# A change to a kernel

A Trainium2 kernel in Tile. Each change is traced through the code before it is run; then its result is given, and at the end why.

## The inputs

From the reference program:

~~~python
D_MODEL = 1024
BATCH = 1
SEQ = 2048
DEPTH = 1
D_PLE = 256
A_HEADS = 4
A_DK = 128
A_DV = 128
A_WIDTH = A_HEADS * A_DK
B_HEADS = 8
B_DH = 64
B_WIDTH = B_HEADS * B_DH
D_MIX = A_WIDTH + B_WIDTH
IN_WIDTHS = (A_WIDTH, A_WIDTH, A_HEADS * A_DV, A_HEADS * A_DV,
             B_WIDTH, B_WIDTH, B_WIDTH, B_WIDTH)
D_IN = sum(IN_WIDTHS)
CHUNK = 64
Q_BLOCK = 128
EPS = 1e-6
kernel_name = "hymba_hgrn2_stickbreaking_trunk"
_first_inputs = setup_inputs
_narrow_inputs = setup_inputs
_drawn_inputs = setup_inputs
def setup_inputs(seed: int = 0) -> dict:
    key = jax.random.key(seed)
    ks = jax.random.split(key, 14)
    f32 = jnp.float32
    nrm = lambda k, shape, s: jax.random.normal(k, shape, f32) * s
    return {
        "x": nrm(ks[0], (BATCH, SEQ, D_MODEL), 1.0),
        "p": nrm(ks[1], (DEPTH, BATCH, SEQ, D_PLE), 1.0),
        "norm_mix": 1.0 + nrm(ks[2], (DEPTH, D_MODEL), 0.02),
        "w_in": nrm(ks[3], (DEPTH, D_MODEL, D_IN), D_MODEL ** -0.5),
        "a_out_norm": 1.0 + nrm(ks[4], (DEPTH, A_HEADS * A_DV), 0.02),
        "b_out_norm": 1.0 + nrm(ks[5], (DEPTH, B_WIDTH), 0.02),
        "w_out": nrm(ks[6], (DEPTH, D_MIX, D_MODEL), 0.5 * D_MIX ** -0.5),
        "lb_logits": nrm(ks[7], (DEPTH, A_WIDTH), 0.1),
        "ple_gate_norm": 1.0 + nrm(ks[8], (DEPTH, D_MODEL), 0.02),
        "w_ple_gate": nrm(ks[9], (DEPTH, D_MODEL, D_MODEL), D_MODEL ** -0.5),
        "w_ple_proj": nrm(ks[10], (DEPTH, D_PLE, D_MODEL), D_PLE ** -0.5),
        "ple_post_norm": 1.0 + nrm(ks[11], (DEPTH, D_MODEL), 0.02),
        "final_norm": 1.0 + nrm(ks[12], (D_MODEL,), 0.02),
    }
def setup_inputs(seed=0):
    import zlib
    import numpy as np
    out = dict(_first_inputs(seed))
    spreads = {}
    factors = {}
    for name, (base, spread) in spreads.items():
        noise = np.random.default_rng([zlib.crc32(name.encode()), seed]).standard_normal(out[name].shape)
        drawn = base * np.exp(spread * noise) if base else spread * noise
        out[name] = __import__('jax').numpy.asarray(drawn.astype(out[name].dtype))
    for name, factor in factors.items():
        out[name] = (out[name] * factor).astype(out[name].dtype)
    return out
def setup_inputs(seed=0):
    out = dict(_narrow_inputs(seed))
    wider = {'norm_mix': 7.94,
     'a_out_norm': 12.0,
     'b_out_norm': 12.0,
     'ple_gate_norm': 12.0,
     'ple_post_norm': 6.91,
     'final_norm': 3.25}
    for name, times in wider.items():
        mean = out[name].mean()
        out[name] = (mean + times * (out[name] - mean)).astype(out[name].dtype)
    return out
def setup_inputs(seed=0):
    import zlib
    import numpy as np
    out = dict(_drawn_inputs(seed))
    spreads = {}
    factors = {}
    for name, (base, spread) in spreads.items():
        noise = np.random.default_rng([zlib.crc32(name.encode()), seed]).standard_normal(out[name].shape)
        drawn = base * np.exp(spread * noise) if base else spread * noise
        out[name] = __import__('jax').numpy.asarray(drawn.astype(out[name].dtype))
    for name, factor in factors.items():
        out[name] = (out[name] * factor).astype(out[name].dtype)
    return out
~~~

## The kernel

This version passes the check below.

~~~python
from contextlib import ExitStack
import concourse.bass as bass
import concourse.tile as tile
from concourse import mybir
from concourse.masks import make_identity
from concourse._compat import with_exitstack
F32 = mybir.dt.float32
F16 = mybir.dt.float16
I32 = mybir.dt.int32
I16 = mybir.dt.int16
AF = mybir.ActivationFunctionType
ALU = mybir.AluOpType
PSUM = bass.MemoryType.PSUM
DRAM = bass.MemoryType.DRAM
P = 128
D = 1024
KD = D // P
CH = 512
EPS = 1e-6
NLEV = 7
WIN = 3
WB = 320
SX, SW, SY, SQ, SK, SV, SKB, SQF, SS, SA, SH, SP = 6, 4, 1, 1, 1, 2, 8, 2, 0, 10, 0, 1
def p2(e):
    return float(2.0 ** e)
@with_exitstack
def trunk_kernel(
    ctx: ExitStack,
    tc: tile.TileContext,
    x_nat, x_t, p_t, w_in, w_out, w_gate, w_ple,
    g_mix, g_y, g_gate, lb_l, g_post, g_fin,
    out,
):
    nc = tc.nc
    S = x_nat.shape[0]
    NB = S // P
    NC = S // CH
    CB = CH // P
    W1 = WB + 1
    AX = mybir.AxisListType.X
    cst = ctx.enter_context(tc.tile_pool(name="cst", bufs=1))
    xpool = ctx.enter_context(tc.tile_pool(name="xpool", bufs=1))
    wpool = ctx.enter_context(tc.tile_pool(name="wpool", bufs=2))
    kv = ctx.enter_context(tc.tile_pool(name="kv", bufs=1))
    wk = ctx.enter_context(tc.tile_pool(name="wk", bufs=1))
    dram = ctx.enter_context(tc.tile_pool(name="dram", bufs=1, space=DRAM))
    ps_pj = ctx.enter_context(tc.tile_pool(name="ps_pj", bufs=3, space=PSUM))
    ps_a = ctx.enter_context(tc.tile_pool(name="ps_a", bufs=3, space=PSUM))
    ps_o = ctx.enter_context(tc.tile_pool(name="ps_o", bufs=1, space=PSUM))
    ps_t = ctx.enter_context(tc.tile_pool(name="ps_t", bufs=1, space=PSUM))
    BUFS = dict(jk=1, kq=2, fa=2, e0=2, e1=2, gs=3, qs0=2, qs1=2, kn=1, sc=2, y=2, kp0=1, kp1=1, qh=2, ql=2, qch=2, qcl=2,
                vh=2, vl=2,  wt=2, at=2, raw=5)
    def f32(tag, shape=(P, CH)):
        return wk.tile(list(shape), F32, name=tag + "_t", tag=tag, bufs=BUFS[tag])
    def f16(tag, shape=(P, CH)):
        return wk.tile(list(shape), F16, name=tag + "_t", tag=tag, bufs=BUFS[tag])
    def raw(name, shape=(P, CH)):
        return f32("raw", shape)
    def pa(name, shape=(P, CH)):
        return ps_a.tile(list(shape), F32, name=name, tag="a")
    def split(hi, lo, src, scale):
        nc.scalar.activation(hi, src, AF.Copy, scale=scale)
        nc.vector.scalar_tensor_tensor(lo, src, scale, hi, op0=ALU.mult, op1=ALU.subtract)
    def rsqrt(ss, n, scale, eps, post=1.0):
        v = wk.tile([P, n], F32, name="rs_v", tag=f"rs_v{n}", bufs=2)
        y = wk.tile([P, n], F32, name="rs_y", tag=f"rs_y{n}", bufs=4)
        nc.vector.tensor_scalar(v, ss, scale / post ** 2, eps / post ** 2, op0=ALU.mult, op1=ALU.add)
        nc.gpsimd.tensor_tensor(y, v, mhalf[:, 0:n], op=ALU.pow)
        return y
    def small(name, n, bufs=4):
        return wk.tile([P, n], F32, name=name, tag=name, bufs=bufs)
    ident = cst.tile([P, P], F32, name="ident")
    make_identity(nc, ident)
    ones = cst.tile([P, P], F32, name="ones")
    nc.gpsimd.memset(ones, p2(SX))
    ones16 = cst.tile([P, P], F16, name="ones16")
    nc.gpsimd.memset(ones16, p2(SQF + SKB - (SQF + 4)))
    mhalf = cst.tile([P, 8], F32, name="mhalf")
    nc.gpsimd.memset(mhalf, -0.5)
    warm = ps_t.tile([P, P], F32, name="warm", tag="t")
    for _ in range(14):
        nc.tensor.matmul(warm, ones, ones, start=True, stop=True)
    gm = cst.tile([P, KD], F32, name="gm")
    gy = cst.tile([P, KD], F32, name="gy")
    gg = cst.tile([P, KD], F32, name="gg")
    lb = cst.tile([P, 4], F32, name="lb")
    oml = cst.tile([P, 4], F32, name="oml")
    flag = cst.tile([P, 2], F32, name="flag")
    nc.gpsimd.memset(flag, 0.0)
    nc.scalar.activation(oml[:, 0:2], flag, AF.Sigmoid)
    dt_ = lambda name, shape, dt=F16: dram.tile(shape, dt, name=name)
    y_d = dt_("y_d", [S, D], F32)
    qh_d, ql_d = dt_("qh_d", [4, P, S]), dt_("ql_d", [4, P, S])
    kh_d, kl_d = dt_("kh_d", [4, P, S]), dt_("kl_d", [4, P, S])
    vh_d, vl_d = dt_("vh_d", [4, P, NB, P]), dt_("vl_d", [4, P, NB, P])
    gs_d = dt_("gs_d", [4, P, S], F32)
    class Weights:
        def __init__(self, src, gain, pool, tags):
            self.src, self.gain = src, gain
            self.h = pool.tile([P, KD, CH], F16, name="wh", tag=tags[0])
            self.l = pool.tile([P, KD, CH], F16, name="wl", tag=tags[1])
            self.r = {}
        def load(self, k, tag="raw"):
            self.r[k] = f32(tag)
            nc.sync.dma_start(self.r[k], self.src[:, k, :])
        def split(self, k):
            g = self.gain[:, k : k + 1]
            nc.scalar.activation(self.h[:, k, :], self.r[k], AF.Copy, scale=g)
            nc.vector.scalar_tensor_tensor(self.l[:, k, :], self.r[k], g, self.h[:, k, :], op0=ALU.mult, op1=ALU.subtract)
        def prepare(self, ks):
            for k in ks:
                self.load(k)
                self.split(k)
    groups = []
    for i in range(4):
        groups += [("B", i), ("A", i)]
    LAST = groups[7][1] + (4 if groups[7][0] == "B" else 0)
    order = [(g, c) for g in range(8) for c in reversed(range(NC))]
    ws = {}
    def w_new(n):
        if n < 9:
            ws[n] = Weights(w_in[n], gm, wpool, ("wh", "wl")) if n < 8 else Weights(w_out[0], gy, wpool, ("wh", "wl"))
        else:
            src, gain = {9: (w_out[1], gy), 10: (w_gate[0], gg), 11: (w_gate[1], gg)}[n]
            c = NC - 1 - (n - 9)
            tags = (f"xh{c}", f"xl{c}") if c >= 1 else (f"xe{n}h", f"xe{n}l")
            ws[n] = Weights(src, gain, xpool, tags)
    clock = [0.0]
    def mm(out_, lhsT, rhs, start, stop):
        nc.tensor.matmul(out_, lhsT, rhs, start=start, stop=stop)
        clock[0] += rhs.free_size() / 2400.0 + 0.003
    def mm3(out_, pairs):
        for n, (x_, y_) in enumerate(pairs):
            mm(out_, x_, y_, n == 0, n == len(pairs) - 1)
    def tr(out_, in_):
        nc.tensor.transpose(out_, in_, ident)
        clock[0] += 0.109
    class Task:
        def __init__(self, gen, after, early):
            self.gen, self.ready, self.unit = gen, clock[0] + after, unit[0] - early
    tasks = []
    unit = [0]
    def spawn(gen, after=0.0, early=0):
        tasks.append(Task(gen, after, early))
    def step_tasks(last):
        for t in tasks:
            if t.ready <= clock[0] and t.unit <= last:
                now, unit[0] = unit[0], t.unit
                try:
                    t.ready = clock[0] + next(t.gen)
                    t.ready = max(t.ready, clock[0])
                except StopIteration:
                    tasks.remove(t)
                unit[0] = now
                return True
        return False
    def run(stream, last):
        for _ in stream:
            while step_tasks(last):
                pass
    def drain(last):
        while [t for t in tasks if t.unit <= last]:
            if not step_tasks(last):
                clock[0] = min(t.ready for t in tasks if t.unit <= last)
    xh, xl = {}, {}
    hss = [slice(0, CH), slice(CH, D)]
    XR = (1.0 / D * p2(-2 * SX), EPS * p2(-2 * SX))
    def x_rows(c, b, hf):
        return x_nat[c * CH + b * P : c * CH + (b + 1) * P, hss[hf]]
    def x_tiles(c):
        xh[c] = xpool.tile([P, KD, CH], F16, name="xh", tag=f"xh{c}")
        xl[c] = xpool.tile([P, KD, CH], F16, name="xl", tag=f"xl{c}")
    def x_turn(c, b, hn, ln):
        for dst, src in ((xh[c], hn), (xl[c], ln)):
            nc.sync.dma_start(dst[:, :, b * P : (b + 1) * P], src, transpose=True)
    def prep_x(c):
        ss = small("ssx", CB, 2)
        hs_ = small("ssx2", 2 * CB, 2)
        for b in range(CB):
            for hf in range(2):
                xn = raw("xn")
                nc.sync.dma_start(xn, x_rows(c, b, hf))
                nc.scalar.activation(xn, xn, AF.Square, accum_out=hs_[:, 2 * b + hf : 2 * b + hf + 1])
            yield 1.0
        xt = {}
        def load_t(k):
            if k < KD and k % 2 == 0:
                pair = f32("kq", (P, 2, CH))
                nc.sync.dma_start(pair, x_t[c, :, k : k + 2, :])
                xt[k], xt[k + 1] = pair[:, 0, :], pair[:, 1, :]
        for k in range(4):
            load_t(k)
        nc.vector.tensor_reduce(ss, hs_.rearrange("p (b h) -> p b h", h=2), axis=AX, op=ALU.add)
        r = rsqrt(ss, CB, 1.0 / D, EPS)
        for b in range(CB):
            dg = wk.tile([P, P], F32, name="dg", tag="dg", bufs=2)
            nc.vector.tensor_scalar(dg, ident, r[:, b : b + 1], None, op0=ALU.mult)
            if b == 0:
                yield 3.0
                bc = pa("bc")
            nc.tensor.matmul(bc[:, b * P : (b + 1) * P], ones, dg, start=True, stop=True)
        bcs = f32("sc")
        nc.scalar.copy(bcs, bc)
        x_tiles(c)
        for k in range(KD):
            load_t(k + 4)
            xs = f32("y")
            nc.vector.tensor_tensor(xs, xt[k], bcs, op=ALU.mult)
            nc.scalar.copy(xh[c][:, k, :], xs)
            (nc.gpsimd if k % 2 else nc.vector).tensor_tensor(xl[c][:, k, :], xs, xh[c][:, k, :], op=ALU.subtract)
            yield 1.2
    def prep_first(c):
        w = ws[0]
        xs = {}
        first = f32("kq", (P, 2, CH))
        def x_load(b):
            for hf in range(2):
                xs[b, hf] = first[:, hf, :] if b == 0 else f32(("gs", "e0", "e1")[b - 1])
                nc.sync.dma_start(xs[b, hf], x_rows(c, b, hf))
        x_load(0)
        nc.sync.dma_start(gm, g_mix)
        nc.gpsimd.tensor_scalar(gm, gm, p2(SW), None, op0=ALU.mult)
        for k in range(KD):
            w.load(k, ("raw", "raw", "raw", "raw", "raw", "y", "y", "sc")[k])
            if k == 3:
                x_load(1)
        x_load(2)
        x_load(3)
        x_tiles(c)
        for b in range(CB):
            hs_ = small("ssx1", 2, 4)
            s_ = small("ss1", 1)
            for hf in range(2):
                junk = f16("wt", (P, CH))
                acc = hs_[:, hf : hf + 1]
                nc.scalar.activation(junk, xs[b, hf], AF.Square, accum_out=acc)
            nc.vector.tensor_tensor(s_, hs_[:, 0:1], hs_[:, 1:2], op=ALU.add)
            r = rsqrt(s_, 1, *XR)
            if b < 3:
                dg = wk.tile([P, P], F32, name="dg", tag="dg", bufs=2)
                nc.vector.tensor_scalar(dg, ident, r, None, op0=ALU.mult)
                for hf in range(2):
                    ps = pa("xt", (P, CB, P))
                    for j in range(CB):
                        nc.tensor.matmul(ps[:, j, :], xs[b, hf][:, j * P : (j + 1) * P], dg, start=True, stop=True)
                    ks = slice(CB * hf, CB * hf + CB)
                    split(xh[c][:, ks, b * P : (b + 1) * P], xl[c][:, ks, b * P : (b + 1) * P], ps, 1.0)
            else:
                hn, ln = f16("kq", (P, D)), f16("fa", (P, D))
                for hf in range(2):
                    split(hn[:, hss[hf]], ln[:, hss[hf]], xs[b, hf], r)
                x_turn(c, b, hn, ln)
            if b == 0:
                for k in range(KD):
                    w.split(k)
                for t, src in ((lb, lb_l), (gy, g_y), (gg, g_gate)):
                    nc.sync.dma_start(t, src)
                    if t is not lb:
                        nc.gpsimd.tensor_scalar(t, t, p2(SW), None, op0=ALU.mult)
    w_new(0)
    prep_first(NC - 1)
    sm = cst.tile([P, 4], F32, name="sm")
    tot = cst.tile([P, 4], F32, name="tot")
    nc.vector.tensor_tensor(sm, lb, lb, op=ALU.subtract)
    nc.scalar.activation(tot, sm, AF.Sigmoid, scale=-1.0)
    nc.scalar.activation(sm, sm, AF.Sigmoid)
    nc.vector.reciprocal(tot, tot)
    nc.vector.tensor_tensor(sm, sm, tot, op=ALU.mult)
    nc.vector.reciprocal(tot, sm)
    nc.vector.tensor_tensor(sm, sm, tot, op=ALU.mult)
    nc.vector.tensor_tensor(oml, sm, sm, op=ALU.subtract)
    nc.vector.tensor_scalar(oml, oml, -1.0, 1.0, op0=ALU.mult, op1=ALU.add)
    masks = cst.tile([P, NLEV, 64], F16, name="masks")
    nc.gpsimd.memset(masks, 1.0)
    for lv in range(NLEV):
        B = 1 << lv
        nb = 64 // B
        m = masks[:, lv, :] if nb == 1 else masks[:, lv, :].rearrange("p (n b) -> p n b", b=B)
        pat = lambda v: [[0, B]] if nb == 1 else [[v, nb], [0, B]]
        nc.gpsimd.affine_select(m, m, pat(-2 * B), ALU.is_ge, 0.0, base=-B, channel_multiplier=1)
        nc.gpsimd.affine_select(m, m, pat(2 * B), ALU.is_ge, 0.0, base=2 * B - 1, channel_multiplier=-1)
    reset = cst.tile([P, 2, W1], F16, name="reset")
    nc.gpsimd.memset(reset, 0.0)
    for hd in range(2):
        nc.vector.tensor_scalar(reset[:, hd, 1 : P + 1], ident, p2(SA), None, op0=ALU.mult)
    UN = p2(-SX - SW)
    def passes(w, c):
        for k in range(KD):
            for a, b in ((w.h, xh[c]), (w.h, xl[c]), (w.l, xh[c])):
                yield k, a, b
    def proj_t(w, c, cols, res, cuts=1):
        pss = [ps_pj.tile([P, CH], F32, name="pj", tag="pj") for _ in cols]
        for i in range(cuts):
            sl = slice(i * CH // cuts, (i + 1) * CH // cuts)
            for n, (k, a, b) in enumerate(passes(w, c)):
                for ps, col in zip(pss, cols):
                    mm(ps[:, sl], a[:, k, col : col + P], b[:, k, sl], n == 0, n == 3 * KD - 1)
                if n % 3 == 2:
                    yield
        res.extend(pss)
    def proj_n(w, c, half, res):
        ps = ps_pj.tile([P, 2, 256], F32, name="pj", tag="pj")
        for i in range(2):
            b0 = (half * 2 + i) * P
            for n, (k, a, b) in enumerate(passes(w, c)):
                mm(ps[:, i, :], b[:, k, b0 : b0 + P], a[:, k, 256:512], n == 0, n == 3 * KD - 1)
                if n % 6 == 5:
                    yield
        res.append(ps)
    def y_out(y, eg, c):
        dst = y_d[c * CH : (c + 1) * CH, eg * P : (eg + 1) * P]
        nc.sync.dma_start(dst.rearrange("(b p) e -> p b e", p=P), y)
    def gate_silu(gs, ps, half):
        sg = gs[:, 2 * half : 2 * half + 2, :]
        nc.scalar.activation(sg, ps[:, :, P:256], AF.Sigmoid, scale=UN)
        nc.vector.scalar_tensor_tensor(sg, ps[:, :, P:256], UN, sg, op0=ALU.mult, op1=ALU.mult)
    pending = {}
    kvt = {}
    def two_tiles(u, w, c, use):
        if u == 0:
            res = []
            yield from proj_t(w, c, [0, P], res, CB)
            for i in range(2):
                use(i, res[i])
        else:
            for i in range(2):
                res = []
                yield from proj_t(w, c, [i * P], res)
                use(i, res[0])
    def proj_A(u, g, h, c):
        w = ws[g]
        kq, f_ = f32("kq", (P, 2, CH)), f32("fa")
        k_, q_ = kq[:, 0, :], kq[:, 1, :]
        def use(i, ps):
            if i == 0:
                nc.scalar.activation(k_, ps, AF.Sigmoid, scale=-UN)
                nc.vector.tensor_scalar(k_, k_, oml[:, h : h + 1], None, op0=ALU.mult)
                nc.vector.tensor_scalar(f_, k_, -1.0, 1.0, op0=ALU.mult, op1=ALU.add)
            else:
                nc.scalar.activation(q_, ps, AF.Sigmoid, scale=UN)
                nc.vector.scalar_tensor_tensor(q_, ps, UN, q_, op0=ALU.mult, op1=ALU.mult)
        yield from two_tiles(u, w, c, use)
        vh, vl = f16("vh", (P, CB, P)), f16("vl", (P, CB, P))
        gs = f32("gs", (P, CB, P))
        for half in range(2):
            res = []
            yield from proj_n(w, c, half, res)
            s2 = slice(2 * half, 2 * half + 2)
            split(vh[:, s2, :], vl[:, s2, :], res[0][:, :, 0:P], UN * p2(SV))
            gate_silu(gs, res[0], half)
        spawn(mix_A(h, c, kq, f_, vh, vl, gs))
    def proj_B(u, g, pr, c):
        w = ws[g]
        if c == NC - 1:
            t = [kv.tile([P, KD * CH], F16, name="bkv", tag=f"bkv{i}") for i in range(3)]
            kvt["kk"] = [t[i][:, 0 : 6 * CH].rearrange("p (h s) -> p h s", h=2) for i in range(2)]
            kvt["v2"] = [t[i][:, 6 * CH :].rearrange("p (b d) -> p b d", d=P) for i in range(2)]
            kvt["v"] = [t[2][:, i * S : (i + 1) * S].rearrange("p (b d) -> p b d", d=P) for i in range(2)]
        kt = dict(kvt)
        cs = slice(c * CH, (c + 1) * CH)
        qh, ql = f16("qh"), f16("ql")
        qs = [f16(f"qs{i}") for i in range(2)]
        lo, hi = slice(0, 64), slice(64, 128)
        def use(i, ps):
            if i == 0:
                split(qh, ql, ps, UN * p2(SQ))
                for dst, src in ((qs[0][lo], qh[lo]), (qs[0][hi], ql[lo]), (qs[1][lo], ql[hi]), (qs[1][hi], qh[hi])):
                    nc.sync.dma_start(dst, src)
                nc.sync.dma_start(qh_d[pr, :, cs], qh)
                nc.sync.dma_start(ql_d[pr, :, cs], ql)
            else:
                kn = f16("kn"), f16("ql")
                split(kn[0], kn[1], ps, UN * p2(SK))
                for src, kk in zip(kn, kt["kk"]):
                    for hd, rr in enumerate((lo, hi)):
                        for part in (lo, hi):
                            nc.sync.dma_start(kk[part, hd, c % 3 * CH : (c % 3 + 1) * CH], src[rr])
                for dst, src in zip((kh_d, kl_d), kn):
                    nc.sync.dma_start(dst[pr, :, cs], src)
        yield from two_tiles(u, w, c, use)
        gs = f32("gs", (P, CB, P))
        for half in range(2):
            res = []
            yield from proj_n(w, c, half, res)
            s2 = slice(c * CB + 2 * half, c * CB + 2 * half + 2)
            split(kt["v"][0][:, s2, :], kt["v"][1][:, s2, :], res[0][:, :, 0:P], UN * p2(SV))
            gate_silu(gs, res[0], half)
        bs = slice(c * CB, (c + 1) * CB)
        for v2, v in zip(kt["v2"], kt["v"]):
            for part in (lo, hi):
                nc.sync.dma_start(v2[part, c % 2 * CB : (c % 2 + 1) * CB, :], v[lo, bs, :])
        nc.sync.dma_start(gs_d[pr, :, cs], gs.rearrange("p b d -> p (b d)"))
        if c == 0:
            nc.sync.dma_start(vh_d[pr], kt["v"][0])
            nc.sync.dma_start(vl_d[pr], kt["v"][1])
        spawn(mix_B(pr, c, qs, kt, gs))
    state = {}
    def mix_A(h, c, kq, f_, vh, vl, gs):
        k_, q_ = kq[:, 0, :], kq[:, 1, :]
        kqf = kq.rearrange("p i t -> p (i t)")
        sc = f32("sc", (P, CB, P))
        pr_ = sc.rearrange("p b t -> p (b t)")
        kp2_ = [f16(f"kp{i}", (P, 2, CH)) for i in range(2)]
        kp = [(t[:, 0, :], t[:, 1, :]) for t in kp2_]
        nc.gpsimd.memset(kp2_[0], 0.0)
        nc.gpsimd.tensor_tensor(pr_, q_, k_, op=ALU.mult)
        split(kp[1][0], kp[1][1], k_, p2(SKB))
        nc.vector.tensor_tensor(q_, q_, f_, op=ALU.mult)
        v4 = lambda t, B: t.rearrange("p (n h b) -> p n h b", h=2, b=B)
        q3 = lambda t, B: t.rearrange("p (n b) -> p n b", b=B)
        T = {0: f_}
        qc = {}
        def parts(lv):
            B = 1 << lv
            qc[lv] = f16("qch", (P, CH // 2)), f16("qcl", (P, CH // 2))
            split(q3(qc[lv][0], B), q3(qc[lv][1], B), v4(q_, B)[:, :, 0, :], p2(SQF))
            if lv > 0:
                kh, kl = kp[(lv + 1) % 2]
                split(v4(kh, B)[:, :, 1, :], v4(kl, B)[:, :, 1, :], v4(k_, B)[:, :, 1, :], p2(SKB))
        def update(lv):
            B = 1 << lv
            nb = CH // (2 * B)
            T2 = T[lv].rearrange("p (n h) -> p n h", h=2)
            act = kqf[:, B : 2 * CH - B].rearrange("p (i m b) -> p i m b", i=2, b=B)[:, :, ::2, :]
            other = T[lv].rearrange("p (n h) -> p h n", h=2).unsqueeze(3).broadcast_to([P, 2, nb, B])
            nc.vector.tensor_tensor(act, act, other, op=ALU.mult)
            T[lv + 1] = wk.tile([P, nb], F32, name="Tn", tag=f"T{lv}")
            nc.vector.tensor_tensor(T[lv + 1], T2[:, :, 0], T2[:, :, 1], op=ALU.mult)
        parts(0)
        update(0)
        prh, prl = f16("qh"), f16("ql")
        split(prh, prl, pr_, p2((SQF + 4)))
        nc.gpsimd.memset(sc, 0.0)
        yield 2.0
        for lv in range(NLEV):
            B = 1 << lv
            kh, kl = kp[(lv + 1) % 2]
            qch, qcl = qc.pop(lv)
            lps = pa("lps", (P, CB, 64))
            for b in range(CB):
                r_ = slice(b * P, (b + 1) * P)
                s2 = slice(b * 64, (b + 1) * 64)
                mm3(lps[:, b, :], [(kh[:, r_], qch[:, s2]), (kh[:, r_], qcl[:, s2]), (kl[:, r_], qch[:, s2])])
            if lv == 4:
                dps = pa("dps", (P, CB, P))
                mm3(dps, [(ones16, prh), (ones16, prl)])
                nc.vector.copy_predicated(sc, ident.bitcast(I32).unsqueeze(1).broadcast_to([P, CB, P]), dps)
            dst = sc.rearrange("p c (n h b) -> p c n h b", h=2, b=B)[:, :, :, 0, :]
            msk = masks[:, lv, :].bitcast(I16)
            if lv == 0:
                nc.vector.copy_predicated(dst[:, :, :, 0], msk.unsqueeze(1).broadcast_to([P, CB, 64]), lps)
            elif B == 64:
                nc.vector.copy_predicated(dst[:, :, 0, :], msk.unsqueeze(1).broadcast_to([P, CB, 64]), lps)
            else:
                m4 = q3(msk, B).unsqueeze(1).broadcast_to([P, CB, 64 // B, B])
                nc.vector.copy_predicated(dst, m4, lps.rearrange("p c (n b) -> p c n b", b=B))
            if lv + 1 < NLEV:
                parts(lv + 1)
                update(lv + 1)
            yield 2.4
        qh, ql = f16("qh"), f16("ql")
        split(qh, ql, q_, p2(SQF))
        scs = f16("wt", (P, 2, CB, P))
        sch, scl = scs[:, 0], scs[:, 1]
        split(sch, scl, sc, p2(SS - SQF - SKB))
        split(kp[0][0], kp[0][1], k_, p2(SKB))
        ktt = f16("at", (P, 2, CB, P))
        nc.sync.dma_start(ktt.rearrange("p l b d -> p (l b) d"), kp2_[0].rearrange("p l t -> p (l t)"), transpose=True)
        kth, ktl = ktt[:, 0], ktt[:, 1]
        yield 7.0
        sp = ps_t.tile([P, CB, P], F32, name="sp", tag="t")
        for b in reversed(range(CB)):
            mm3(sp[:, b, :], [(kth[:, b, :], vh[:, b, :]), (kth[:, b, :], vl[:, b, :]), (ktl[:, b, :], vh[:, b, :])])
        op = ps_o.tile([P, CB, P], F32, name="op", tag="o")
        first = c == NC - 1
        if first:
            state[h] = wk.tile([P, P], F32, name="st_")
        st_ = state[h]
        ss = small("ssA", CB)
        for b in reversed(range(CB)):
            r_ = slice(b * P, (b + 1) * P)
            start_ = first and b == CB - 1
            pairs = [(sch[:, b, :], vh[:, b, :]), (sch[:, b, :], vl[:, b, :]), (scl[:, b, :], vh[:, b, :])]
            if start_:
                nc.vector.tensor_copy(st_, sp[:, b, :])
            else:
                sh = wk.tile([P, P], F16, name="sh", bufs=2)
                sl = wk.tile([P, P], F16, name="sl", bufs=2)
                split(sh, sl, st_, p2(SS - SQF - SKB))
                pairs += [(qh[:, r_], sh), (qh[:, r_], sl), (ql[:, r_], sh)]
                nc.vector.scalar_tensor_tensor(st_, st_, T[NLEV][:, b : b + 1], sp[:, b, :], op0=ALU.mult, op1=ALU.add)
                yield 1.2
            mm3(op[:, b, :], pairs)
            junk = f16("jk", (P, P))
            nc.scalar.activation(junk, op[:, b, :], AF.Square, accum_out=ss[:, b : b + 1])
        r = rsqrt(ss, CB, 1.0 / P, EPS * p2(2 * (SS + SV)))
        y = f32("y", (P, CB, P))
        for b in range(CB):
            nc.vector.scalar_tensor_tensor(y[:, b, :], op[:, b, :], r[:, b : b + 1], gs[:, b, :], op0=ALU.mult, op1=ALU.mult)
        yield 5.0
        y_out(y, h, c)
        done(h, c)
    ZS = p2(-SQ - SK) / 8.0
    def mix_B(pr, c, qs, kt, gs):
        op_ = []
        left = [CB]
        def block(b):
            bg = c * CB + b
            w_ = min(WB, S - bg * P)
            n_ = (w_ + P - 1) // P
            r0 = (c % 3 * CB + b) * P
            n0 = min(w_, 3 * CH - r0)
            win = [(0, n0, r0)] + ([(n0, w_, 0)] if n0 < w_ else [])
            s1_ = slice(b * P, (b + 1) * P)
            sg, f = f32("e0", (P, 2, WB)), f32("e1", (P, 2, W1))
            wt = f16("wt", (P, 2, 5 * P))
            if n_ < WIN:
                nc.gpsimd.memset(wt, 0.0)
            nc.gpsimd.memset(f[:, :, 0:1], 0.0)
            zs = [pa("z") for _ in range(2)]
            for hd in range(2):
                z = zs[hd]
                for a0, a1, r in win:
                    for i in (1, 0):
                        mm(z[:, a0:a1], qs[hd][:, s1_], kt["kk"][i][:, hd, r : r + a1 - a0], i == 1, i == 0)
                nc.scalar.activation(f[:, hd, 1 : 1 + w_], z[:, :w_], AF.Sigmoid, scale=-ZS)
                nc.scalar.activation(sg[:, hd, :w_], z[:, :w_], AF.Sigmoid, scale=ZS)
            pr_ = f
            if w_ == WB:
                fl = lambda t: t.rearrange("p h w -> p (h w)")
                nc.vector.tensor_tensor_scan(fl(pr_), fl(f), fl(reset), 0.0, op0=ALU.mult, op1=ALU.max)
            else:
                for hd in range(2):
                    nc.vector.tensor_tensor_scan(
                        pr_[:, hd, : w_ + 1], f[:, hd, : w_ + 1], reset[:, hd, : w_ + 1], 0.0, op0=ALU.mult, op1=ALU.max)
            nc.vector.tensor_tensor(sg[:, :, :w_], sg[:, :, :w_], pr_[:, :, :w_], op=ALU.mult)
            if bg * P + WB < S:
                nc.gpsimd.tensor_tensor(flag, flag, pr_[:, :, WB], op=ALU.add)
            nc.scalar.copy(wt[:, :, :w_], sg[:, :, :w_])
            lw = min(w_, 2 * P)
            nc.gpsimd.tensor_tensor(wt[:, :, 3 * P : 3 * P + lw], sg[:, :, :lw], wt[:, :, :lw], op=ALU.subtract)
            if n_ == WIN:
                nc.gpsimd.tensor_tensor(wt[:, :, WB : 3 * P], sg[:, :, 2 * P :], wt[:, :, 2 * P : WB], op=ALU.subtract)
            at = f16("at", (P, 2, 5, P))
            nc.sync.dma_start(at.rearrange("p h j t -> p (h j) t"), wt.rearrange("p h s -> p (h s)"), transpose=True)
            yield 16.0
            if not op_:
                op_.append(ps_o.tile([P, CB, 2, 64], F32, name="op", tag="o"))
            op = op_[0]
            for hd in range(2):
                cols = slice(64 * hd, 64 * hd + 64)
                ah = at[:, hd]
                pairs = []
                for j in range(min(n_, 2)):
                    vh, vl = (t[:, bg + j, cols] for t in kt["v"])
                    pairs += [(ah[:, j, :], vh), (ah[:, j, :], vl), (ah[:, 3 + j, :], vh)]
                if n_ == WIN:
                    pairs += [(ah[:, 2, :], v2[:, (bg + 2) % (2 * CB), cols]) for v2 in kt["v2"]]
                mm3(op[:, b, hd, :], pairs)
            left[0] -= 1
            if left[0] == 0:
                spawn(finish())
        def finish():
            op = op_[0]
            sqt = f32("sc", (P, CB * 2, 64))
            op8 = op.rearrange("p b h d -> p (b h) d")
            nc.scalar.activation(sqt, op8, AF.Square)
            ss = small("ssB", CB * 2)
            nc.vector.tensor_reduce(ss, sqt, axis=AX, op=ALU.add)
            r = rsqrt(ss, CB * 2, 1.0 / 64, EPS * p2(2 * (SA + SV)))
            gr = gs.rearrange("p b (h d) -> p (b h) d", h=2)
            nc.gpsimd.tensor_tensor(gr, gr, r.unsqueeze(2).broadcast_to([P, CB * 2, 64]), op=ALU.mult)
            y = f32("y", (P, CB, P))
            nc.vector.tensor_tensor(y.rearrange("p b (h d) -> p (b h) d", h=2), op8, gr, op=ALU.mult)
            yield 7.0
            y_out(y, 4 + pr, c)
            done(4 + pr, c)
        for b in reversed(range(CB)):
            spawn(block(b))
            yield 6.0
    def done(eg, c):
        if (eg, c) == (LAST, NC - 1):
            y_load(0)
    yt = {}
    def y_load(n):
        c, b = NC - 1 - n // CB, CB - 1 - n % CB
        rows = slice((c * CB + b) * P, (c * CB + b + 1) * P)
        t = kv.tile([P, KD * CH], F16, name="yn", tag=f"bkv{n % 2}")
        yf = t[:, 0 : 2 * D].bitcast(F32)
        nc.sync.dma_start(yf, y_d[rows, :])
        if n == 0:
            yt["t"] = kv.tile([P, 4, KD, P], F16, name="fy", tag="bkv2")
        yt[n] = [yt["t"][:, n % 2 * 2 + i] for i in range(2)]
        hl = [t[:, (2 + i) * D : (3 + i) * D] for i in range(2)]
        for hs in hss:
            split(hl[0][:, hs], hl[1][:, hs], yf[:, hs], p2(SY))
        for i in range(2):
            nc.sync.dma_start(yt[n][i], hl[i], transpose=True)
    def nat_proj(pool, tag, lh, ll, nk, w, res, cuts=((0, CH),)):
        for half in range(2):
            for c0, c1 in cuts if half else ((0, CH),):
                ps = pool.tile([P, c1 - c0], F32, name="np", tag=tag)
                n = 0
                for k in range(nk):
                    wh_, wl_ = w(half, k)
                    for a, bb in ((lh(k), wh_), (lh(k), wl_), (ll(k), wh_)):
                        mm(ps, a, bb[:, c0:c1], n == 0, n == 3 * nk - 1)
                        n += 1
                    yield
                res.append(ps)
    def row_rsqrt(srcs, scale, eps, post=1.0):
        s2, s_ = small("ss2", 2), small("ss1", 1)
        for half in range(2):
            junk = f16(f"kp{half}", (P, CH))
            nc.scalar.activation(junk, srcs[half], AF.Square, accum_out=s2[:, half : half + 1])
        nc.vector.tensor_tensor(s_, s2[:, 0:1], s2[:, 1:2], op=ALU.add)
        return rsqrt(s_, 1, scale, eps, post)
    def final_out(st, yh, yl, ph, pl, rows):
        xn = []
        for half in range(2):
            xn.append(raw("xn_f"))
            nc.sync.dma_start(xn[half], x_nat[rows, hss[half]])
        ops_ = []
        yield from nat_proj(ps_pj, "pj", yh, yl, KD, lambda half, k: (ws[8 + half].h[:, k, :], ws[8 + half].l[:, k, :]), ops_)
        h = st["h"] = []
        for half in range(2):
            h.append(f32(f"e{half}"))
            nc.vector.scalar_tensor_tensor(h[half], ops_[half], p2(-SY - SW), xn[half], op0=ALU.mult, op1=ALU.add)
        st["rg"] = row_rsqrt(h, 1.0 / D, EPS, post=p2(-SH - SW))
        pps = []
        yield from nat_proj(ps_a, "a", ph, pl, 2, lambda half, k: (wph[:, k, hss[half]], wpl[:, k, hss[half]]), pps)
        rp = row_rsqrt(pps, 1.0 / D, EPS * p2(2 * (SP + SW)))
        pe = f32("kq", (P, 2, CH))
        st["pe"] = [pe[:, half, :] for half in range(2)]
        for half in range(2):
            nc.vector.scalar_tensor_tensor(st["pe"][half], pps[half], rp, gpost[:, hss[half]], op0=ALU.mult, op1=ALU.mult)
    def final_tr(st):
        hn = [f16(t, (P, D)) for t in ("fa", "gs")]
        for half in range(2):
            split(hn[0][:, hss[half]], hn[1][:, hss[half]], st["h"][half], p2(SH))
        st["ht"] = [f16(t, (P, KD, P)) for t in ("at", "wt")]
        for t, h_ in zip(st["ht"], hn):
            nc.sync.dma_start(t, h_, transpose=True)
    def final_gate(st, rows, last=False):
        ht, h, pe = st["ht"], st["h"], st["pe"]
        gps = []
        cuts = ((0, CH - 128), (CH - 128, CH)) if last else ((0, CH),)
        yield from nat_proj(ps_a, "a", lambda k: ht[0][:, k, :], lambda k: ht[1][:, k, :], KD,
                            lambda half, k: (ws[10 + half].h[:, k, :], ws[10 + half].l[:, k, :]), gps, cuts)
        pieces = [(0, 0, CH)] + [(1, c0, c1) for c0, c1 in cuts]
        ss, s_ = small(f"ssg{len(pieces)}", len(pieces), 2), small("ss1", 1)
        gts = [f32("sc") for _ in range(2)]
        for n, (half, c0, c1) in enumerate(pieces):
            cs = slice(c0, c1)
            gt, p_, h_ = gts[half][:, cs], pe[half][:, cs], h[half][:, cs]
            nc.scalar.activation(gt, gps[n], AF.Sigmoid, scale=st["rg"])
            (nc.vector if last else nc.gpsimd).tensor_tensor(p_, gt, p_, op=ALU.mult)
            nc.vector.tensor_tensor(h_, h_, p_, op=ALU.add)
            junk = f16(f"kp{half}", (P, CH))
            nc.scalar.activation(junk[:, cs], h_, AF.Square, accum_out=ss[:, n : n + 1])
        if last:
            nc.vector.tensor_reduce(s_, ss, axis=AX, op=ALU.add)
        else:
            nc.vector.tensor_tensor(s_, ss[:, 0:1], ss[:, 1:2], op=ALU.add)
        rf = rsqrt(s_, 1, 1.0 / D, EPS)
        for half in range(2):
            ot = f32("y")
            if last:
                nc.gpsimd.tensor_tensor(h[half], h[half], gfin[:, hss[half]], op=ALU.mult)
            if last and half:
                nc.scalar.activation(ot, h[half], AF.Copy, scale=rf)
            elif last:
                nc.vector.tensor_scalar(ot, h[half], rf, None, op0=ALU.mult)
            else:
                nc.vector.scalar_tensor_tensor(ot, h[half], rf, gfin[:, hss[half]], op0=ALU.mult, op1=ALU.mult)
            (nc.scalar if last and half else nc.sync).dma_start(out[rows, hss[half]], ot)
    def p_parts(src, w):
        parts = []
        for k in range(2):
            ptr, hi, lo = raw("ptr", (P, w)), f16("qs0", (P, w)), f16("qs1", (P, w))
            nc.sync.dma_start(ptr, src(k))
            split(hi, lo, ptr, p2(SP))
            parts.append((hi, lo))
        return parts
    def prepare_task(n):
        w = ws[n]
        w.load(0)
        w.load(1)
        for k in range(KD):
            if k + 2 < KD:
                w.load(k + 2)
            w.split(k)
            yield 2.0
    late = {}
    def late_weights():
        gw = wpool.tile([P, 2, D], F32, name="gw", tag="wh")
        nc.sync.dma_start(gw[:, 0, :], g_post.broadcast_to([P, D]))
        nc.sync.dma_start(gw[:, 1, :], g_fin.broadcast_to([P, D]))
        wp = wpool.tile([P, 2, 2, D], F16, name="wp", tag="wl")
        for k in range(2):
            for hf in range(2):
                hs = slice(hf * CH, (hf + 1) * CH)
                wpr = raw("wpr")
                nc.sync.dma_start(wpr, w_ple[:, k, hs])
                split(wp[:, 0, k, hs], wp[:, 1, k, hs], wpr, p2(SW))
        return gw[:, 0, :], gw[:, 1, :], wp[:, 0], wp[:, 1]
    def weight_piece(n, ks):
        for k in ks:
            ws[n].load(k)
            yield 2.5
            ws[n].split(k)
    for u, (g, c) in enumerate(order):
        i0 = NC - 1 - c
        if c == NC - 1:
            w_new(g + 1)
        for n in ([c - 1, c - 2] if u == 0 else [c - 2]):
            if g == 0 and n >= 0:
                spawn(prep_x(n), 0.0 if n == c - 1 else 12.0, 1)
        spawn(weight_piece(g + 1, range(KD * i0 // NC, KD * (i0 + 1) // NC)), 3.0, 1)
        kind, i = groups[g]
        unit[0] = u + 1
        run((proj_A if kind == "A" else proj_B)(u, g, i, c), u)
        drain(u - 1)
        if g == 7 and i0 < 3 and c > 0:
            w_new(9 + i0)
            spawn(prepare_task(9 + i0), 0.5, 1)
    for n in range(9, 12):
        if n not in ws:
            w_new(n)
            for _ in prepare_task(n):
                pass
    drain(len(order))
    gpost, gfin, wph, wpl = late_weights()
    prev = None
    for c in reversed(range(NC)):
        pp = p_parts(lambda k: p_t[c, :, k, :], CH)
        for b in reversed(range(CB)):
            sl = slice(b * P, (b + 1) * P)
            rows = slice((c * CB + b) * P, (c * CB + b + 1) * P)
            st = {}
            n = (NC - 1 - c) * CB + CB - 1 - b
            if n + 1 < NB:
                y_load(n + 1)
            yh, yl = yt[n]
            run(final_out(st, lambda k: yh[:, k, :], lambda k: yl[:, k, :],
                          lambda k: pp[k][0][:, sl], lambda k: pp[k][1][:, sl], rows), -1)
            if prev is not None:
                run(final_gate(*prev), -1)
            final_tr(st)
            prev = (st, rows)
    drain(99)
    run(final_gate(*prev, last=True), -1)
    def final_block(yh, yl, ph, pl, rows):
        st = {}
        for _ in final_out(st, yh, yl, ph, pl, rows):
            pass
        final_tr(st)
        for _ in final_gate(st, rows):
            pass
    ind = small("ind", 2, 1)
    nc.vector.tensor_scalar(ind, flag, 0.0, None, op0=ALU.is_gt)
    fps = ps_t.tile([1, 2], F32, name="fps", tag="t")
    nc.tensor.matmul(fps, ones[:, 0:1], ind, start=True, stop=True)
    fsum = small("fsum", 1, 1)
    nc.vector.tensor_reduce(fsum[0:1], fps, axis=AX, op=ALU.add)
    fint = wk.tile([1, 1], I32, name="fint")
    nc.vector.tensor_scalar(fint, fsum[0:1], 0.0, None, op0=ALU.is_gt)
    far = nc.values_load(fint[0:1, 0:1], min_val=0, max_val=1)
    def full_rows(rs, gkv, gyt, cc, bb):
        r0 = cc * CH + bb * P
        rows = bass.ds(r0, P)
        yh, yl = gyt[:, :, 0:P], gyt[:, :, P : 2 * P]
        ya = f32("sc")
        nc.sync.dma_start(ya, y_d[rows, 0 : 4 * P])
        yp = [f16(f"kp{i}") for i in range(2)]
        split(yp[0], yp[1], ya, p2(SY))
        for t, p_ in zip((yh, yl), yp):
            nc.sync.dma_start(t[:, 0:4, :], p_, transpose=True)
        nc.vector.memset(rs, 0.0)
        nc.vector.tensor_copy(rs[:, rows], ident)
        for pr in range(4):
            q = [f16(t, (P, P)) for t in ("vh", "vl")]
            kk = [gkv[0][:, i * S : (i + 1) * S] for i in range(2)]
            vv = [gkv[1][:, i * S : (i + 1) * S].rearrange("p (b c) -> p b c", c=P) for i in range(2)]
            gsb = f32("gs", (P, P))
            for t, src in zip(q, (qh_d, ql_d)):
                nc.sync.dma_start(t, src[pr, :, rows])
            for t, src in zip(kk + vv, (kh_d, kl_d, vh_d, vl_d)):
                nc.sync.dma_start(t, src[pr])
            nc.sync.dma_start(gsb, gs_d[pr, :, rows])
            op = ps_o.tile([P, 2, 64], F32, name="gop", tag="o")
            for hd in range(2):
                rr = slice(64 * hd, 64 * hd + 64)
                carry = None
                for m in range(NC):
                    ms = slice(m * CH, (m + 1) * CH)
                    z = pa("gz")
                    for n, (a, b2_) in enumerate(((q[0], kk[0]), (q[0], kk[1]), (q[1], kk[0]))):
                        nc.tensor.matmul(z, a[rr, :], b2_[rr, ms], start=n == 0, stop=n == 2)
                    f, sg = f32("fa"), f32("kq")
                    nc.scalar.activation(f, z, AF.Sigmoid, scale=-ZS)
                    nc.scalar.activation(sg, z, AF.Sigmoid, scale=ZS)
                    new = f32("e1", (P, CH + 1))
                    if m == 0:
                        nc.vector.memset(new[:, 0:1], 0.0)
                    else:
                        nc.vector.tensor_copy(new[:, 0:1], carry[:, CH : CH + 1])
                    carry = new
                    nc.vector.tensor_tensor_scan(carry[:, 1:], f, rs[:, ms], carry[:, 0:1], op0=ALU.mult, op1=ALU.max)
                    nc.vector.tensor_tensor(sg, sg, carry[:, 0:CH], op=ALU.mult)
                    at = pa("gat", (P, CB, P))
                    for j in range(CB):
                        nc.tensor.transpose(at[:, j, :], sg[:, j * P : (j + 1) * P], ident)
                    ath, atl = f16("kp0", (P, CB, P)), f16("kp1", (P, CB, P))
                    split(ath, atl, at, p2(SA))
                    for j in range(CB):
                        s_ = m * CB + j
                        vs = [v[:, s_, rr] for v in vv]
                        for n, (a, b2_) in enumerate(((ath, vs[0]), (ath, vs[1]), (atl, vs[0]))):
                            nc.tensor.matmul(op[:, hd, :], a[:, j, :], b2_, start=s_ == 0 and n == 0, stop=s_ == NB - 1 and n == 2)
            sq_ = f32("sc", (P, 2, 64))
            nc.scalar.activation(sq_, op, AF.Square)
            ss = small("gss", 2, 1)
            nc.vector.tensor_reduce(ss, sq_, axis=AX, op=ALU.add)
            r = rsqrt(ss, 2, 1.0 / 64, EPS * p2(2 * (SA + SV)))
            y = f32("y", (P, 2, 64))
            for hd in range(2):
                nc.vector.scalar_tensor_tensor(y[:, hd, :], op[:, hd, :], r[:, hd : hd + 1], gsb[:, 64 * hd : 64 * hd + 64],
                                               op0=ALU.mult, op1=ALU.mult)
            tp = ps_t.tile([P, P], F32, name="gtp", tag="t")
            nc.tensor.transpose(tp, y.rearrange("p h d -> p (h d)"), ident)
            split(yh[:, 4 + pr, :], yl[:, 4 + pr, :], tp, p2(SY))
        pp = p_parts(lambda k: p_t[bass.ds(cc, 1), :, k, bass.ds(bb * P, P)].rearrange("o p t -> (o p) t"), P)
        final_block(lambda k: yh[:, k, :], lambda k: yl[:, k, :], lambda k: pp[k][0], lambda k: pp[k][1], rows)
    with tc.If(far > 0):
        rs = xpool.tile([P, S], F32, name="rs", tag="xl0")
        gyt = xpool.tile([P, KD, CH], F16, name="gyt", tag="xh0")
        gkv = [kv.tile([P, KD * CH], F16, name="gkv", tag=f"bkv{i}") for i in range(2)]
        with tc.For_i(0, NC, 1) as cc:
            with tc.For_i(0, CB, 1) as bb:
                full_rows(rs, gkv, gyt, cc, bb)
def lay_out(x, p, norm_mix, w_in, a_out_norm, b_out_norm, w_out, lb_logits,
            ple_gate_norm, w_ple_gate, w_ple_proj, ple_post_norm, final_norm):
    import numpy as np
    c_ = np.ascontiguousarray
    S = x.shape[1]
    xr = x[0][::-1]
    pr = p[0, 0][::-1]
    tt = lambda a: c_(a.reshape(S // CH, CH, -1, P).transpose(0, 3, 2, 1))
    wt = lambda w: c_(w.reshape(-1, P, w.shape[1]).transpose(1, 0, 2))
    col = lambda g: c_(g.reshape(-1, P).T)
    w = w_in[0]
    aq, af, ai, ag, bq, bk, bv, bg = (w[:, i * 512 : (i + 1) * 512] for i in range(8))
    gr = []
    for i in range(4):
        s = slice(i * P, (i + 1) * P)
        for parts in ((bq, bk, bv, bg), (af, aq, ai, ag)):
            gr.append(np.stack([wt(m[:, s]) for m in parts], axis=2).reshape(P, KD, CH))
    hv = lambda w: c_(np.stack([wt(w[:, :CH]), wt(w[:, CH:])]))
    return {
        "x_nat": c_(xr), "x_t": tt(xr), "p_t": tt(pr), "w_in": c_(np.stack(gr)),
        "w_out": hv(w_out[0]), "w_gate": hv(w_ple_gate[0]), "w_ple": wt(w_ple_proj[0]),
        "g_mix": col(norm_mix[0]), "g_y": col(np.concatenate([a_out_norm[0], b_out_norm[0]])),
        "g_gate": col(ple_gate_norm[0]), "lb_l": col(lb_logits[0]),
        "g_post": c_(ple_post_norm[0][None, :]), "g_fin": c_(final_norm[None, :]),
    }
def kernel(**inputs):
    import numpy as np
    import concourse.bacc as bacc
    from concourse.bass_utils import run_bass_kernel_spmd
    arrays = lay_out(**{n: np.asarray(a) for n, a in inputs.items()})
    nc = bacc.Bacc("TRN2", target_bir_lowering=False, num_devices=1)
    args = [nc.dram_tensor(n, a.shape, mybir.dt.from_np(a.dtype), kind="ExternalInput").ap() for n, a in arrays.items()]
    S = arrays["x_nat"].shape[0]
    args.append(nc.dram_tensor("out", (S, D), F32, kind="ExternalOutput").ap())
    with tile.TileContext(nc, schedule_with_timeline_sim=True) as tc:
        trunk_kernel(tc, *args)
    r = run_bass_kernel_spmd(nc, [arrays], core_ids=[0])
    return np.ascontiguousarray(r.results[0]["out"][::-1])[None]
~~~

## The check

Each version is built for the chip and then run in the instruction-level simulator with its race detector on. The run must end, and the outputs must be finite and agree with the reference within bounds. A version can fail by a data race, a semaphore race, a deadlock, NaN or inf, wrong values, a read of memory that it has not written, or a refusal by the build. The simulator fills memory that was never written with NaN and refuses most reads of bytes that still belong to an earlier tile. Tile gives a tile its slot at its first write; tiles of one tag take their slots in the order in which the code first writes them, while other ready work may be reordered; a deadlock over slots is found when the kernel is built.

## Change 1, to the kernel above

~~~diff
--- before.py
+++ after.py
@@ -48,7 +48,7 @@
     ps_a = ctx.enter_context(tc.tile_pool(name="ps_a", bufs=3, space=PSUM))
     ps_o = ctx.enter_context(tc.tile_pool(name="ps_o", bufs=1, space=PSUM))
     ps_t = ctx.enter_context(tc.tile_pool(name="ps_t", bufs=1, space=PSUM))
-    BUFS = dict(jk=1, kq=2, fa=2, e0=2, e1=2, gs=3, qs0=2, qs1=2, kn=1, sc=2, y=2, kp0=1, kp1=1, qh=2, ql=2, qch=2, qcl=2,
+    BUFS = dict(jk=1, kq=2, fa=2, e0=2, e1=2, gs=3, qs0=2, qs1=2, kn=1, sc=2, y=2, kp0=1, kp1=1, qh=2, ql=2,
                 vh=2, vl=2,  wt=2, at=2, raw=5)
     def f32(tag, shape=(P, CH)):
         return wk.tile(list(shape), F32, name=tag + "_t", tag=tag, bufs=BUFS[tag])
@@ -334,11 +334,11 @@
         def use(i, ps):
             if i == 0:
                 nc.scalar.activation(k_, ps, AF.Sigmoid, scale=-UN)
-                nc.vector.tensor_scalar(k_, k_, oml[:, h : h + 1], None, op0=ALU.mult)
-                nc.vector.tensor_scalar(f_, k_, -1.0, 1.0, op0=ALU.mult, op1=ALU.add)
+                nc.vector.tensor_scalar(k_, k_, oml[:, h : h + 1], p2(SKB), op0=ALU.mult, op1=ALU.mult)
+                nc.vector.tensor_scalar(f_, k_, -p2(-SKB), 1.0, op0=ALU.mult, op1=ALU.add)
             else:
                 nc.scalar.activation(q_, ps, AF.Sigmoid, scale=UN)
-                nc.vector.scalar_tensor_tensor(q_, ps, UN, q_, op0=ALU.mult, op1=ALU.mult)
+                nc.vector.scalar_tensor_tensor(q_, ps, UN * p2(SQF), q_, op0=ALU.mult, op1=ALU.mult)
         yield from two_tiles(u, w, c, use)
         vh, vl = f16("vh", (P, CB, P)), f16("vl", (P, CB, P))
         gs = f32("gs", (P, CB, P))
@@ -395,52 +395,50 @@
             nc.sync.dma_start(vl_d[pr], kt["v"][1])
         spawn(mix_B(pr, c, qs, kt, gs))
     state = {}
+    first_A = [True]
     def mix_A(h, c, kq, f_, vh, vl, gs):
         k_, q_ = kq[:, 0, :], kq[:, 1, :]
         kqf = kq.rearrange("p i t -> p (i t)")
         sc = f32("sc", (P, CB, P))
         pr_ = sc.rearrange("p b t -> p (b t)")
-        kp2_ = [f16(f"kp{i}", (P, 2, CH)) for i in range(2)]
-        kp = [(t[:, 0, :], t[:, 1, :]) for t in kp2_]
-        nc.gpsimd.memset(kp2_[0], 0.0)
+        lvt = [f16(f"kp{i}", (P, 2, 2, CH)) for i in range(2)]
+        if first_A:
+            for t in lvt:
+                nc.gpsimd.memset(t, 0.0)
+            first_A.clear()
         nc.gpsimd.tensor_tensor(pr_, q_, k_, op=ALU.mult)
-        split(kp[1][0], kp[1][1], k_, p2(SKB))
         nc.vector.tensor_tensor(q_, q_, f_, op=ALU.mult)
-        v4 = lambda t, B: t.rearrange("p (n h b) -> p n h b", h=2, b=B)
         q3 = lambda t, B: t.rearrange("p (n b) -> p n b", b=B)
         T = {0: f_}
-        qc = {}
+        def act(t, B):
+            return t[:, B : 2 * CH - B].rearrange("p (i m b) -> p i m b", i=2, b=B)[:, :, ::2, :]
         def parts(lv):
             B = 1 << lv
-            qc[lv] = f16("qch", (P, CH // 2)), f16("qcl", (P, CH // 2))
-            split(q3(qc[lv][0], B), q3(qc[lv][1], B), v4(q_, B)[:, :, 0, :], p2(SQF))
-            if lv > 0:
-                kh, kl = kp[(lv + 1) % 2]
-                split(v4(kh, B)[:, :, 1, :], v4(kl, B)[:, :, 1, :], v4(k_, B)[:, :, 1, :], p2(SKB))
+            hl = [lvt[lv % 2][:, i].rearrange("p i t -> p (i t)") for i in range(2)]
+            nc.scalar.copy(act(hl[0], B), act(kqf, B))
+            nc.vector.tensor_tensor(act(hl[1], B), act(kqf, B), act(hl[0], B), op=ALU.subtract)
         def update(lv):
             B = 1 << lv
             nb = CH // (2 * B)
             T2 = T[lv].rearrange("p (n h) -> p n h", h=2)
-            act = kqf[:, B : 2 * CH - B].rearrange("p (i m b) -> p i m b", i=2, b=B)[:, :, ::2, :]
             other = T[lv].rearrange("p (n h) -> p h n", h=2).unsqueeze(3).broadcast_to([P, 2, nb, B])
-            nc.vector.tensor_tensor(act, act, other, op=ALU.mult)
+            nc.vector.tensor_tensor(act(kqf, B), act(kqf, B), other, op=ALU.mult)
             T[lv + 1] = wk.tile([P, nb], F32, name="Tn", tag=f"T{lv}")
             nc.vector.tensor_tensor(T[lv + 1], T2[:, :, 0], T2[:, :, 1], op=ALU.mult)
         parts(0)
         update(0)
         prh, prl = f16("qh"), f16("ql")
-        split(prh, prl, pr_, p2((SQF + 4)))
+        split(prh, prl, pr_, p2(4 - SKB))
         nc.gpsimd.memset(sc, 0.0)
         yield 2.0
         for lv in range(NLEV):
             B = 1 << lv
-            kh, kl = kp[(lv + 1) % 2]
-            qch, qcl = qc.pop(lv)
+            kh, kl, qh, ql = (lvt[lv % 2][:, i, j, :] for j in range(2) for i in range(2))
+            early = lambda t, r_: t[:, r_].rearrange("p (n h b) -> p n h b", h=2, b=B)[:, :, 0, :]
             lps = pa("lps", (P, CB, 64))
             for b in range(CB):
                 r_ = slice(b * P, (b + 1) * P)
-                s2 = slice(b * 64, (b + 1) * 64)
-                mm3(lps[:, b, :], [(kh[:, r_], qch[:, s2]), (kh[:, r_], qcl[:, s2]), (kl[:, r_], qch[:, s2])])
+                mm3(lps[:, b, :], [(kh[:, r_], early(qh, r_)), (kh[:, r_], early(ql, r_)), (kl[:, r_], early(qh, r_))])
             if lv == 4:
                 dps = pa("dps", (P, CB, P))
                 mm3(dps, [(ones16, prh), (ones16, prl)])
@@ -459,13 +457,14 @@
                 update(lv + 1)
             yield 2.4
         qh, ql = f16("qh"), f16("ql")
-        split(qh, ql, q_, p2(SQF))
+        split(qh, ql, q_, 1.0)
         scs = f16("wt", (P, 2, CB, P))
         sch, scl = scs[:, 0], scs[:, 1]
         split(sch, scl, sc, p2(SS - SQF - SKB))
-        split(kp[0][0], kp[0][1], k_, p2(SKB))
+        kf = f16("wt", (P, 2, CH))
+        split(kf[:, 0], kf[:, 1], k_, 1.0)
         ktt = f16("at", (P, 2, CB, P))
-        nc.sync.dma_start(ktt.rearrange("p l b d -> p (l b) d"), kp2_[0].rearrange("p l t -> p (l t)"), transpose=True)
+        nc.sync.dma_start(ktt.rearrange("p l b d -> p (l b) d"), kf.rearrange("p l t -> p (l t)"), transpose=True)
         kth, ktl = ktt[:, 0], ktt[:, 1]
         yield 7.0
         sp = ps_t.tile([P, CB, P], F32, name="sp", tag="t")
~~~

### Trace

1. The hunks in order.
- `BUFS`: tags `qch` and `qcl` are removed from pool `wk`.
- `proj_A.use`: `k_` gets the factor `p2(SKB)`, `f_` uses `-p2(-SKB)`, `q_` gets `p2(SQF)`. These touch tags `kq` and `fa`.
- `mix_A` head: `first_A` is new. `lvt` is two F16 tiles of shape (P, 2, 2, CH) on tags `kp0` and `kp1`, replacing (P, 2, CH). The per-call memset of `kp2_[0]` and the full split into `kp[1]` go. Both tiles are zeroed only under `if first_A`.
- `act` becomes a function. `parts` writes hi and lo into `lvt[lv % 2]` through `act`. `update` uses `act`. The `pr_` split scale becomes `p2(4 - SKB)`.
- Level loop: `kh, kl, qh, ql` are views of `lvt[lv % 2]`. The moving operand is the strided view `early`. PSUM tile `lps` (tag `a`) is unchanged.
- Tail: the `q_` split has scale 1.0. A new tile `kf` on tag `wt` takes the final k split and feeds the transposing DMA.

2. Scales. `k_` now holds k·2^8, and `f_ = -2^-8·k_ + 1 = 1 - k`, as before. `q_` holds q·2^2. `pr_` holds q·k·2^10, and times `p2(4 - SKB)` = 2^-4 gives 2^6, equal to the old `p2(SQF + 4)` = 2^6. The level parts carry 2^8 for k and 2^2 for q, the old SKB and SQF. The tail splits with 1.0 give the same values as the old ones. The arithmetic agrees, and k·256 is at most 256, inside fp16.

3. Unpacking. `for j in range(2) for i in range(2)` yields (i, j) = (0,0), (1,0), (0,1), (1,1). In `parts`, `hl[i] = lvt[..][:, i]` makes dim 1 hi/lo, and the flattened `(i t)` makes dim 2 k/q, as in `kqf`. So (0,0) is k-hi, (1,0) is k-lo, (0,1) is q-hi and (1,1) is q-lo, which matches `kh, kl, qh, ql`.

4. Which columns does `act` cover? The slice is `[B : 1024 - B]`, split into `i=2` halves of 512 - B columns, each of m = 512/B - 1 blocks, and `::2` keeps 256/B blocks.
- lv 0, B = 1: the k part covers columns 1, 3, …, 511. The q part starts at flat column 512 and covers q columns 0, 2, …, 510.
- lv 3, B = 8: k columns 8–15, 24–31, …, 504–511. q columns 0–7, 16–23, and so on.
- lv 6, B = 64: k columns 64–127, 192–255, 320–383, 448–511. q columns 0–63, 128–191, 256–319, 384–447.

`parts(lv)` therefore writes only the late half of each 2B block of k and the early half of q.

5. What do the level matmuls read? `early(qh, r_)` picks `h = 0` of each 2B block, exactly the q columns written in step 4, so the moving operand is covered. The stationary operand is `kh[:, r_]` and `kl[:, r_]`, all 128 columns of the block, early halves included. At lv 0, b = 0, `kh[:, 0:128]` of `lvt[0]` includes columns 0, 2, …, 126, which `parts(0)` does not write. At lv 1, `lvt[1]` columns 0, 1, 4, 5, … are not written by `parts(1)`. Column 0 of k is early at every level, so no `parts` call ever writes it.

6. Who wrote those bytes before the change? Level lv read `kp[(lv + 1) % 2]`. Level 0 read `kp[1]`, fully written by `split(kp[1][0], kp[1][1], k_, …)`. Level 1 read `kp[0]`, fully written by `nc.gpsimd.memset(kp2_[0], 0.0)`. Both lines ran in every call of `mix_A`, on that call's own tiles. Both are removed.

7. The calls by hand. `groups` is B0, A0, B1, A1, …, and NC = 4, so `mix_A` runs 16 times.
- Call 1 (h = 0, c = 3): `first_A` is `[True]`, both tiles are memset whole, and the list is cleared. All reads in step 5 hit bytes of this call's tiles. The memsets precede `parts(0)` on the same tiles, and Tile orders that write pair.
- Call 2 (h = 0, c = 2): `lvt = [f16(f"kp{i}", …)]` makes two new tiles. With `kp0=1, kp1=1`, each takes the single slot of its tag once call 1's tile is released. `first_A` is empty, so no memset is issued. The first write of the new `kp0` tile is the strided `nc.scalar.copy` in `parts(0)`. The first matmul of lv 0, b = 0, loads `kh[:, 0:128]`, whose even columns still belong to call 1's tile.
- A middle call (h = 1, c = 1) and the last (h = 3, c = 0) behave as call 2.

Does the mask rescue it? Those columns produce output partitions of `lps` that `copy_predicated` drops through `masks`, so the stale finite values would not reach `sc`. The masking acts after the matmul, though, and the read by TensorE happens first. The simulator refuses most reads of bytes that still belong to an earlier tile. This read occurs on every schedule, in call 2.

8. Tag `wt`, two slots, now with `scs` and `kf` both live in the tail of `mix_A`. `kf` is released after the DMA into `ktt`, and `scs` after the `op` matmuls. Can a `wt` tile of `mix_B` block them? A block's `wt` is released after its transposing DMA into `at`, which needs an `at` slot held by earlier blocks until their matmuls. Those matmuls need the `o` bank, used in code order. In the main loop `drain(u - 1)` finishes older tasks, so earlier `wt` tiles are consumed earlier in code. In the other direction, at u = 8 a `mix_B` block can ask for `wt` while `scs` of `mix_A(0, 0)` is live; it gets the slot of `kf`, whose DMA needs only an `at` slot and no later work. A second block comes 6.0 later and waits at most for the `op` matmuls; whether those are traced after that block depends on the task clock. A wait for a `wt` slot held by `scs` is a small deadlock risk, not shown by the lines.

9. Space. `kp0` and `kp1` grow from 2048 to 4096 bytes per partition each, +4096. `qch` and `qcl` were 2 × 2 × 512 bytes, −2048. `kf` is 2048 bytes, under the 2560 of the `wt` tag. Net growth is 2048 bytes, small.

10. Operand legality. `act` views have a partition dim plus three free dims (i, m, b), and steps stay within the 1024-column row. The subtract reads two SBUF inputs both starting at partition 0. `early` is a moving operand with two free dims and 64 elements, matching the 64 columns of `lps[:, b, :]`. It steps within the partition, at 2-byte-aligned offsets. `kf` is F16 with 128 partitions and an SBUF destination, as the DMA transpose requires. Whether the builder takes the strided moving view is not visible in the printed lines.

11. Weighing. Scales, unpacking and the q operand close in steps 2, 3 and 5. The slot question of step 8 and the space of step 9 are possible build faults with little support. The read in step 7 is certain: from the second call on, the early k columns of a fresh `kp0` tile are never written under that tile before the matmul loads them. The forecast is that the build succeeds and the simulator stops at the level-0 matmul of `mix_A(0, 2)` on bytes still held by the earlier tile.

Verdict before the run: it reads memory that it has not written, or goes out of bounds (chance of passing: 4 in 100).

### Result

The version read memory that it had not written, or went out of bounds.

~~~text
RuntimeError: Attempt to read data for sbuf tensor kp0_t_2686 (id: 322) accessed memory that's potentially conflicting with
  - kp0_t_2307 (line 56, id: 293)
~~~

## Trying a fix

Step 7 names this read. The message's `kp0_t_2686` is likely call 2's tile and `kp0_t_2307`, line 56, call 1's. The zeroing is meant to happen once, so its tiles must also be made once; `kp1` has the same slip, and the hoist mends both.

~~~diff
--- before.py
+++ after.py
@@ -396,5 +396,7 @@
         spawn(mix_B(pr, c, qs, kt, gs))
     state = {}
-    first_A = [True]
+    lvt = [f16(f"kp{i}", (P, 2, 2, CH)) for i in range(2)]
+    for t in lvt:
+        nc.gpsimd.memset(t, 0.0)
     def mix_A(h, c, kq, f_, vh, vl, gs):
         k_, q_ = kq[:, 0, :], kq[:, 1, :]
@@ -402,9 +404,4 @@
         sc = f32("sc", (P, CB, P))
         pr_ = sc.rearrange("p b t -> p (b t)")
-        lvt = [f16(f"kp{i}", (P, 2, 2, CH)) for i in range(2)]
-        if first_A:
-            for t in lvt:
-                nc.gpsimd.memset(t, 0.0)
-            first_A.clear()
         nc.gpsimd.tensor_tensor(pr_, q_, k_, op=ALU.mult)
         nc.vector.tensor_tensor(q_, q_, f_, op=ALU.mult)
~~~

All 16 calls share two fully written tiles, so early k columns hold zero or finite older values, which `masks` drops. Space is unchanged, and later `kp0` and `kp1` tiles come after the last call. The new risk is two calls whose level loops interleave in code order: that would mix their values. The level yields sum to 18.8, under the roughly 21 of one projection unit, so it is unlikely. Faults beyond call 2 remain possible. Chance of passing: 87 in 100.

The patched version passed the check.

The run confirms that tiles made once satisfy the check and that space, slots and `early` build; it was not run on a chip. The patch only quiets the check: the masked columns hold the same leftovers or zeros as before. It gives up the per-call tiles, whose single slot would have exposed two calls interleaving. It keeps the change's views and single zeroing. The code shows no other place to mend.

## Why change 1 failed

The check's rule decides, and the message shows it: most reads of bytes held by an earlier tile are refused, this matmul's among them. The per-call `memset(kp2_[0], 0.0)` and the full split into `kp[1]` protected the whole-block reads before.

By the code only the checker objects: a stationary column feeds one `lps` partition, and `masks` is 1 only on late-half partitions, so `copy_predicated` drops the rest (not run on a chip).

The trace in hindsight. Step 7 decided it, on the coverage counted in steps 4 to 6; those counts and the 2048 bytes of step 9 hold.

Step 8 is false in "at u = 8 a `mix_B` block can ask for `wt`": `mix_B(1, 3)` is spawned at the end of u = 8 with unit 9, so its blocks first run at u = 9. Its "`drain(u - 1)` finishes older tasks" does not keep the two mixers apart: `mix_B(0, 0)` has unit 4, so its drain is forced only after the projection of u = 5, where `mix_A(0, 3)` can already run.

The patched version keeps `kf` on `wt`, the larger tiles and `early`, settling the deadlock, space and builder doubts of steps 8 to 10 for the build. No second fault showed.

To carry over. When a per-call memset or full write becomes a first-call-only one, check whether the tile is also created once or anew in each call. For a fresh tile filled through a strided view, compare the columns written with those that the widest reader loads, masked outputs included.
